# A change to a kernel

A Trainium2 kernel in Tile. Each change is traced through the code before it is run; then its result is given, and at the end why.

## The inputs

From the reference program:

~~~python
D_MODEL = 1024
BATCH = 1
SEQ = 512
DEPTH = 1
SSM_GROUP = 16
SSM_WIDTH = D_MODEL // 2
SSM_GROUPS = SSM_WIDTH // SSM_GROUP
SSM_STATE = 64
CONV_WIDTH = D_MODEL
CONV_K = 3
D_FF = 4 * D_MODEL
NORM_EPS = 1e-6
DT_MIN = 1e-3
DT_MAX = 1e-1
SPLIT_SIZES = (SSM_WIDTH, CONV_WIDTH, CONV_WIDTH, CONV_WIDTH, D_MODEL, D_MODEL)
IN_COLS = sum(SPLIT_SIZES)
SPLIT_POINTS = tuple(int(v) for v in np.cumsum(SPLIT_SIZES)[:-1])
CTX_LEN = 256
GRID_W = 64
MIX_W = D_MODEL
F_W = MIX_W // 2
F_GROUPS = 4
F_GROUP_W = F_W // F_GROUPS
DN_W = MIX_W - F_W
DN_HEADS = 4
DK = DN_W // DN_HEADS
DV = DN_W // DN_HEADS
QK_W = DN_HEADS * DK
V_W = DN_HEADS * DV
CONV_CH = 2 * QK_W + V_W
W_IN = F_W + CONV_CH + V_W + 4 * DN_HEADS
CHUNK = 64
N_GROUPS = 4
EXPERTS_PER_GROUP = 8
N_EXPERTS = N_GROUPS * EXPERTS_PER_GROUP
TOP_K = 2
D_EXPERT = D_MODEL // 2
MOE_BLOCK = 128
EPS = 1e-6
_drawn_inputs = setup_inputs
def setup_inputs(seed=0):
    out = dict(first_inputs(seed))
    for name, value in second_inputs(seed + 1).items():
        if name != "x":
            out[name + "_2"] = value
    return out
def setup_inputs(seed=0):
    import zlib
    import numpy as np
    out = dict(_drawn_inputs(seed))
    spreads = {}
    factors = {'lam_re': 64.0,
     'lam_im': 30.208,
     'log_dt': 28.752,
     'ssm_b_re': 39.779,
     'ssm_b_im': 31.544,
     'ssm_c_re': 38.712,
     'ssm_c_im': 40.552,
     'conv_b': 4.546,
     'norm_mlp_g': 2.725,
     'ctx_2': 5.347,
     'c_ctx_2': 8.0,
     'b_mod_2': 4.131,
     'norm1_g_2': 7.313,
     'onorm_g_2': 8.0,
     'norm2_g_2': 4.418,
     'b_group_2': 8.0,
     'b_router_2': 25.938,
     'final_g_2': 8.456}
    for name, (base, spread) in spreads.items():
        noise = np.random.default_rng([zlib.crc32(name.encode()), seed]).standard_normal(out[name].shape)
        drawn = base * np.exp(spread * noise) if base else spread * noise
        out[name] = __import__('jax').numpy.asarray(drawn.astype(out[name].dtype))
    for name, factor in factors.items():
        out[name] = (out[name] * factor).astype(out[name].dtype)
    return out
~~~

## The kernel

This version passes the check below. Parts that the changes do not touch are left out, as marked.

~~~python
import math
import numpy as np
from contextlib import ExitStack
import concourse.bass as bass
from concourse import mybir
F32 = mybir.dt.float32
F32R = mybir.dt.float32r
I32 = mybir.dt.int32
AF = mybir.ActivationFunctionType
ALU = mybir.AluOpType
PSUM = bass.MemoryType.PSUM
P = 128
D = 1024
T = 512
# ... lines 15 to 21 stand in the diff
    f32 = np.float32
    p = np.arange(P)
    q = p % 64
    j64 = np.arange(64)
    j32 = np.arange(32)
    parts = {}
    parts["ident"] = np.eye(P)
    same = (p[:, None] // 64) == (p[None, :] // 64)
    parts["triF"] = same & (p[:, None] <= p[None, :])
    parts["triB"] = same & (p[:, None] >= p[None, :])
    parts["same"] = same
    parts["triS"] = p[:, None] < p[None, :]
    parts["mS0"] = j64[None, :] < q[:, None]
    parts["mS1"] = j64[None, :] > q[:, None]
    parts["mI0"] = j64[None, :] >= q[:, None]
    parts["mI1"] = j64[None, :] <= q[:, None]
    r = p % 32
    parts["i32"] = j32[None, :] == r[:, None]
    for s in (1, 2, 4, 8, 16):
        up = ((r[:, None] // (2 * s)) == (j32[None, :] // (2 * s))) \
            & ((r[:, None] // s) % 2 == 0) & ((j32[None, :] // s) % 2 == 1)
        lo = ((r[:, None] // (2 * s)) == (j32[None, :] // (2 * s))) \
            & ((r[:, None] // s) % 2 == 1) & ((j32[None, :] // s) % 2 == 0)
        if s == 1:
            parts["l1_0"], parts["l1_1"] = -1.0 * lo, -1.0 * up
        else:
# ... lines 48 to 54 stand in the diff
        cols += v.shape[1]
    out["c_pack"] = np.concatenate([v.astype(f32) for v in parts.values()], 1)
    sel = np.zeros((8, 8, P), f32)
    for i in range(8):
        sel[i, i] = 1.0
    out["c_sel"] = sel.reshape(8, 8 * P)
    def cs(num, den):
        a = 2 * np.pi * ((num % den).astype(np.float64)) / den
        return np.cos(a).astype(f32), np.sin(a).astype(f32)
    c, s = cs(p[:, None] * p[None, :], P)
    out["c_dft1"] = np.concatenate([c, s], 1)
    t = np.arange(256)
    d2 = np.zeros((P, 2, 2, 2, 256), f32)
    for par in range(2):
        c, s = cs(t[:, None] * (2 * t[None, :] + par), T)
# ... lines 70 to 75 left out
class Kern:
    def __init__(self, tc, es, ins):
        self.tc, self.nc, self.es, self.ins = tc, tc.nc, es, ins
        self.n = 0
        self.fillers = []
    def nm(self, s):
        self.n += 1
        return f"{s}_{self.n}"
    def pool(self, name, bufs=1, space=None, es=None, **kw):
        es = es or self.es
        if space is None:
            return es.enter_context(self.tc.tile_pool(name=name, bufs=bufs, **kw))
        return es.enter_context(self.tc.tile_pool(name=name, bufs=bufs, space=space, **kw))
# ... lines 89 to 99 left out
    def weights(self, w, r0, kt, c0, cols):
        nc = self.nc
        W = self.wp.tile([P, 8, 256], F32, tag="w", bufs=2, name=self.nm("w"))
        nc.sync.dma_start(
            W[:, :kt, :cols], w[r0:r0 + kt * P, c0:c0 + cols].rearrange("(k p) c -> p k c", p=P))
        for c in range(0, cols, P):
            H = self.wp.tile([P, 8, P], F32R, tag="wh", bufs=2, name=self.nm("wh"))
            L = self.wp.tile([P, 8, P], F32R, tag="wl", bufs=2, name=self.nm("wl"))
            nc.scalar.copy(H[:, :kt], W[:, :kt, c:c + P])
            self.lsub.tensor_sub(L[:, :kt], W[:, :kt, c:c + P], f(H[:, :kt]))
            yield H, L
    def acc3(self, ps, H, L, aH, aL, kt, sl=slice(None)):
        nc = self.nc
        for k in range(kt):
            nc.tensor.matmul(ps, H[:, k], aH[:, k, sl], start=(k == 0), stop=False)
            nc.tensor.matmul(ps, H[:, k], aL[:, k, sl], start=False, stop=False)
        for k in range(kt):
            nc.tensor.matmul(ps, L[:, k], aH[:, k, sl], start=False, stop=(k == kt - 1))
    def dense(self, w, aH, aL, consume, c0, ncols, r0=0, kt=8, fill=0):
        m = 0
        for c in range(c0, c0 + ncols, 256):
            for H, L in self.weights(w, r0, kt, c, 256):
                ps = self.pp.tile([P, T], F32, tag="acc", bufs=3, name=self.nm("acc"))
# ... lines 123 to 126 left out
    def split(self, src, H, L):
        self.nc.scalar.copy(H, src)
        self.nc.vector.tensor_sub(L, src, f(H))
    def rsqrt(self, out, v, w, q, scale, eps):
        nc = self.nc
        nc.vector.tensor_scalar(w, v, scale, eps, op0=ALU.mult, op1=ALU.add)
# ... lines 133 to 137 left out
    def exp_small(self, pool, out, x, shape, tag):
        nc = self.nc
        k = pool.tile(shape, F32, tag=tag + "k", name=self.nm("ek"))
        r = pool.tile(shape, F32, tag=tag + "r", name=self.nm("er"))
        x0 = pool.tile(shape, F32, tag=tag + "x", name=self.nm("ex"))
        ki = pool.tile(shape, I32, tag=tag + "i", name=self.nm("ei"))
# ... lines 144 to 161 left out
    def setup(self):
        nc = self.nc
        ins = self.ins
        self.cp = self.pool("const")
        self.wes = ExitStack()
        self.es.enter_context(self.wes)
        self.wp = self.pool("wts", es=self.wes, side="right")
        self.pp = self.pool("ps", space=PSUM, es=self.ppes)
        self.lsub = nc.vector
        pk = self.cp.tile([P, ins["c_pack"].shape[1]], F32, name="pk")
        nc.scalar.dma_start(pk, ins["c_pack"])
        self.c = {k: pk[:, o:o + n] for k, (o, n) in COFF.items()}
        self.ident = self.c["ident"]
        self.ones = self.cp.tile([P, P], F32, name="ones")
        nc.vector.memset(self.ones, 1.0)
        tes = ExitStack()
        tp = self.pool("setup", es=tes)
        rows = [("b_in", 44), ("norm_mix_g", 8), ("conv_b", 8), ("conv_w", 24), ("norm_mlp_g", 8),
# ... lines 180 to 185 left out
        for name, n in rows:
            a = ins[name]
            while len(a.shape) > 2:
                a = a[0]
            if len(a.shape) == 2:
# ... lines 191 to 201 left out
        pt = self.pp.tile([P, T], F32, tag="tp", bufs=1, name=self.nm("tp"))
        nc.tensor.transpose(pt[:, :32], lr, self.ident[:32, :32])
        nc.vector.tensor_copy(self.lam, pt[:, :32])
# ... lines 205 to 208 left out
        for nm_, o, n in (("group", 0, 4), ("router", 4, 32)):
            nc.scalar.dma_start(self.wr[:, :, o:o + n], ins[f"w_{nm_}_2"][0].rearrange("(k p) c -> p k c", p=P))
            nc.scalar.dma_start(self.br[:, o:o + n], ins[f"b_{nm_}_2"].to_broadcast([P, n]))
    def transpose(self, out, in_, eng=None):
        nc = self.nc
        pt = self.pp.tile([P, T], F32, tag="tp", bufs=1, name=self.nm("tp"))
        nc.tensor.transpose(pt[:, :P], in_, self.ident)
        (eng or nc.vector).tensor_copy(out, pt[:, :P])
    def load_rows(self, ap, tag, pool=None):
        xt = (pool or self.ap_).tile([P, 4, D], F32, tag=tag, name=self.nm("xt"))
        for t in range(4):
            (self.nc.sync, self.nc.scalar)[t % 2].dma_start(xt[:, t], ap[t * P:(t + 1) * P, :])
        return xt
    def to_cols(self, xt, take):
        for k in range(KD):
            pt = self.pp.tile([P, T], F32, tag="acc", bufs=3, name=self.nm("acc"))
            for t in range(4):
                self.nc.tensor.transpose(pt[:, t * P:(t + 1) * P], xt[:, t, k * P:(k + 1) * P], self.ident)
            take(k, pt)
    def load_x(self, ap):
        nc = self.nc
        ss, rr, rw, rq = (self.cp.tile([P, 4], F32, name="x" + n) for n in ("ss", "rr", "rw", "rq"))
        xt = self.load_rows(ap, "D")
        for t in range(4):
            sq = self.a2.tile([P, D], F32, tag="F", name=f"sq{t}")
            nc.scalar.activation(sq, xt[:, t], AF.Square, accum_out=ss[:, t:t + 1])
        self.rsqrt(rr, ss, rw, rq, 1.0 / D, 1e-6)
        xn = self.ap_.tile([P, 4, D], F32, tag="E", name="xn")
        for t in range(4):
            nc.vector.tensor_scalar(xn[:, t], xt[:, t], rr[:, t:t + 1], None, op0=ALU.mult)
        g = self.v["norm_mix_g"]
        def take(k, pt):
            nc.scalar.activation(self.aH[:, k], pt, AF.Copy, scale=g[:, k:k + 1])
            nc.vector.scalar_tensor_tensor(
                self.aL[:, k], pt, g[:, k:k + 1], f(self.aH[:, k]), op0=ALU.mult, op1=ALU.subtract)
        self.to_cols(xn, take)
    def s5_prep(self, kp, sp):
        nc, ins = self.nc, self.ins
# ... lines 247 to 250 left out
        ldt, dt, mag, th, k, r, x2, s4, c4, tmp = (t(n) for n in
            ("ldt", "dt", "mag", "th", "kk", "rr", "x2", "s4", "c4", "tmp"))
        for g2 in range(2):
            src = ins["log_dt"][0].rearrange("(j g) -> g j", g=2)[g2:g2 + 1, :]
            nc.scalar.dma_start(ldt[64 * g2:64 * g2 + 64, :], src.to_broadcast([64, 16]))
        V = nc.vector
# ... lines 257 to 261 left out
        V.tensor_scalar(k, k, MAGIC, None, op0=ALU.subtract)
# ... lines 263 to 269 left out
        V.tensor_scalar(q, r, 0.25, None, op0=ALU.mult)
# ... lines 271 to 275 left out
        V.scalar_tensor_tensor(s4, s4, 1.0, q, op0=ALU.add, op1=ALU.mult)
# ... lines 277 to 281 left out
        V.tensor_scalar(c4, c4, 1.0, None, op0=ALU.add)
# ... lines 283 to 312 left out
        V.tensor_tensor(fa, abB, f(ph).unsqueeze(2).broadcast_to(FS), op=ALU.mult)
        V.tensor_scalar(fb, fa, MAGIC, MAGIC, op0=ALU.add, op1=ALU.subtract)
        V.tensor_sub(fa, fa, fb)
        V.tensor_tensor(fb, abB, pl.unsqueeze(2).broadcast_to(FS), op=ALU.mult)
# ... lines 317 to 353 left out
    def s5(self, sp, u, zH, zL):
        nc = self.nc
        V, G = nc.vector, nc.gpsimd
        S = [P, T]
        def t(tag, bufs=1):
            return sp.tile(S, F32, tag=tag, bufs=bufs, name=self.nm(tag))
        st = {}
        for j in range(16):
# ... lines 362 to 368 left out
            sn, cs = t("sn", 2), t("cs", 2)
# ... lines 370 to 387 left out
            zr, zi = m2, m4
# ... lines 389 to 415 left out
    def block1(self):
        nc, ins = self.nc, self.ins
        V, A = nc.vector, nc.scalar
        B = [P, KD, T]
# ... lines 420 to 428 left out
        xH, xL = self.aH, self.aL
# ... lines 430 to 444 left out
        cH = ap_.tile(B, F32R, tag="D", name="cH")
        cL = ap_.tile(B, F32R, tag="E", name="cL")
        cw, cb = self.v["conv_w"], self.v["conv_b"]
# ... lines 448 to 490 left out
            s = tp.tile([P, T], F32, tag="sg", bufs=2, name=self.nm("sg"))
# ... lines 492 to 498 left out
        mH = ap_.tile(B, F32R, tag="D", name="mH")
        mL = ap_.tile(B, F32R, tag="E", name="mL")
        def take_gs(m, ps):
            s = tp.tile([P, T], F32, tag="sg", bufs=2, name=self.nm("sg"))
# ... lines 503 to 510 left out
        self.hT = hT = hp.tile(B, F32, tag="hT", name="hT")
# ... lines 512 to 525 left out
                s = tp.tile([P, T], F32, tag="sg", bufs=2, name=self.nm("sg"))
# ... lines 527 to 533 left out
        xp = self.pool("ctxk", es=fes)
# ... lines 535 to 537 left out
            fH = ap_.tile(B, F32R, tag="D", name=self.nm("fH"))
            fL = ap_.tile(B, F32R, tag="E", name=self.nm("fL"))
            def take_f(m, ps):
                r = tp.tile([P, T], F32, tag="sg", bufs=2, name=self.nm("sg"))
# ... lines 542 to 546 left out
                ps = self.pp.tile([P, T], F32, tag="acc", bufs=3, name=self.nm("acc"))
                nc.tensor.matmul(ps, self.ones, sq, start=True, stop=True)
                w = tp.tile([P, T], F32, tag="sg", bufs=2, name=self.nm("sg"))
# ... lines 550 to 552 left out
                s = tp.tile([P, T], F32, tag="sg", bufs=2, name=self.nm("sg"))
# ... lines 554 to 560 left out
                            s = tp.tile([P, T], F32, tag="sg", bufs=2, name=self.nm("sg"))
# ... lines 562 to 570 left out
        nc, ins = self.nc, self.ins
# ... lines 572 to 600 left out
    def mod(self):
        nc, ins = self.nc, self.ins
        with ExitStack() as es:
            mp = self.pool("mod", es=es)
# ... lines 605 to 608 left out
            pt = self.pp.tile([P, T], F32, tag="tp", bufs=1, name=self.nm("tp"))
# ... lines 610 to 620 left out
            for n in range(3):
# ... lines 622 to 632 left out
                rows = mp.tile([P, 512], F32, tag="rows", bufs=1, name=self.nm("rows"))
# ... lines 634 to 637 left out
                pt = self.pp.tile([P, T], F32, tag="tp", bufs=1, name=self.nm("tp"))
# ... lines 639 to 645 left out
    def gates(self, dp, aH, aL, nt):
        nc = self.nc
        V, A = nc.vector, nc.scalar
        S = [P, nt, 8]
        ps = self.pp.tile([P, T], F32, tag="acc", bufs=3, name=self.nm("acc"))
        for t in range(nt):
            o = ps[:, 16 * t:16 * t + 16]
            sl = slice(t * P, (t + 1) * P)
# ... lines 654 to 657 left out
        pv = ps[:, :16 * nt].rearrange("p (t c) -> p t c", c=16)
        def t_(n):
            return dp.tile(S, F32, tag=n, name=self.nm(n))
# ... lines 661 to 666 left out
        A.activation(e, e, AF.Ln, bias=1.0)
        V.scalar_tensor_tensor(g, gx, 0.0, e, op0=ALU.max, op1=ALU.add)
        V.tensor_tensor(g, g, self.ea.unsqueeze(1).broadcast_to(S), op=ALU.mult)
        V.tensor_scalar(g, g, -1.0, None, op0=ALU.mult)
        return beta, g
    def delta(self, dp, nt, kT, k_tok, v_tok, beta, g, qT, Sb, fresh, E, oT):
        nc = self.nc
        V, A, M = nc.vector, nc.scalar, nc.tensor
# ... lines 675 to 679 left out
        def t_(tag, shape, dt=F32, bufs=1):
            return dp.tile(shape, dt, tag=tag, bufs=bufs, name=self.nm(tag))
        def q_(name):
            return self.pp.tile([P, T], F32, tag="q", bufs=4, name=self.nm(name))
        c = self.c
        S8 = [P, nt, 8]
        ps = q_("gc")
# ... lines 687 to 695 left out
        V.tensor_tensor(egl, gl_ps, gc, op=ALU.subtract)
# ... lines 697 to 700 left out
        pt = self.pp.tile([P, T], F32, tag="tp", bufs=1, name=self.nm("tp"))
# ... lines 702 to 709 left out
        for hd in range(8):
# ... lines 711 to 715 left out
            for par in range(2):
                sl = slice(64 * par, 64 * par + 64)
# ... lines 718 to 727 left out
        A.activation(Zf, Zf, AF.Exp, scale=-1.0)
        Zv = Z.rearrange("p (d h) t j -> p d (h t) j", d=2)
        def pairs(aT, bT, out, mask, scale):
            for b in range(banks):
                ps = q_("kk")
                for h in range(b * hpb, (b + 1) * hpb):
                    for t in range(nt):
                        for par in range(2):
                            o = ps[64 * par:64 * par + 64, ((h - b * hpb) * nt + t) * 64:][:, :64]
                            sl = slice(t * P + 64 * par, t * P + 64 * par + 64)
                            M.matmul(o, aT[:, h, sl], bT[:, h, sl], start=True, stop=True,
                                     tile_position=(0, 64 * par), skip_group_check=True)
                hs = slice(b * hpb * nt, (b + 1) * hpb * nt)
# ... lines 741 to 754 left out
        D, Dt, Pq = inv[:, 0], inv[:, 1], inv[:, 2]
        for q in range(4):
            sl = slice(32 * q, 32 * q + 32)
# ... lines 758 to 763 left out
        V.tensor_tensor(Df, Df, i32b, op=ALU.add)
        V.transpose(Dt.rearrange("p d a j -> p (d a j)"), D.rearrange("p d a j -> p (d a j)"))
        nb2 = (2 * HT * 32) // 512
        def small(lhs, rhs, name):
            res = [q_(name) for _ in range(nb2)]
            for i in range(2 * HT):
                d, a = divmod(i, HT)
                for q in range(4):
                    sl = slice(32 * q, 32 * q + 32)
# ... lines 773 to 796 left out
        for q in range(4):
            sl = slice(32 * q, 32 * q + 32)
            V.tensor_copy(U[sl, :, :, 32 * (q % 2):32 * (q % 2) + 32], Dt[sl])
        for step in range(2):
            res = [q_("cp") for _ in range(nb2)]
            for i in range(2 * HT):
                d, a = divmod(i, HT)
                for par in range(2):
# ... lines 805 to 807 left out
                    if step == 0:
                        lhs, rhs, rows = m[src, d, a, 32 * d:32 * d + 32], Dt[src, d, a], src
                    else:
                        lhs, rhs, rows = D[dst, d, a], Pq[dst, d, a], dst
                    M.matmul(res[b][dst, o:o + 32], lhs, rhs, start=True, stop=True,
                             tile_position=(rows.start, dst.start), skip_group_check=True)
            for d in range(2):
                for par in range(2):
                    dst = slice(64 * par + 32 * d, 64 * par + 32 * d + 32)
                    for b in range(nb2):
# ... lines 818 to 820 left out
                        pv = res[b].rearrange("p (a j) -> p a j", j=32)[dst, lo - b * 16:hi - b * 16]
# ... lines 822 to 836 left out
        for h in range(4):
            for par in range(2):
                sl = slice(64 * par, 64 * par + 64)
# ... lines 840 to 854 left out
        if oT is not None:
            oT = oT()
        S = None if fresh else Sb[0]
        vb = t_("m", [P, nt, 512])
        for r in range(nch):
            fc = {0: r, 1: nch - 1 - r}
            es = t_("egr", [P, 4], bufs=2)
            for d in range(2):
                t, par = divmod(fc[d], 2)
                sl = slice(64 * par, 64 * par + 64)
                V.tensor_copy(es[sl], egl[sl, t, 4 * d:4 * d + 4])
            vn = self.pp.tile([P, T], F32, tag="tp", bufs=1, name=self.nm("vn"))
            for d in range(2):
                t, par = divmod(fc[d], 2)
                sl = slice(64 * par, 64 * par + 64)
# ... lines 870 to 873 left out
            if S is not None:
                for h in range(4):
                    hv = slice(h * P, (h + 1) * P)
                    for d in range(2):
                        t, par = divmod(fc[d], 2)
                        sl = slice(64 * par, 64 * par + 64)
# ... lines 880 to 888 left out
            for d in range(2):
                t, par = divmod(fc[d], 2)
                sl = slice(64 * par, 64 * par + 64)
# ... lines 892 to 903 left out
            if qT is not None:
                for d in range(2):
                    t, par = divmod(fc[d], 2)
                    sl = slice(64 * par, 64 * par + 64)
# ... lines 908 to 919 left out
                    pv = po[:, :256].rearrange("p (h j) -> p h j", h=4)
# ... lines 921 to 930 left out
        ps = self.pp.tile([P, T], F32, tag="tp", bufs=1, name=self.nm("tp"))
        nc.tensor.matmul(ps[:, :n], self.ones, sq, start=True, stop=True)
        self.rsqrt(rs, ps[:, :n], sq, q, 1.0, 1e-6)
        nc.vector.scalar_tensor_tensor(a, a, scale, rs, op0=ALU.mult, op1=ALU.mult)
    def tok(self, src, dst, nt, h):
        nc = self.nc
        pt = self.pp.tile([P, T], F32, tag="tp", bufs=1, name=self.nm("tp"))
# ... lines 938 to 940 left out
    def ctx_path(self, xp):
        nc, ins = self.nc, self.ins
        V, A = nc.vector, nc.scalar
# ... lines 944 to 950 left out
        xp = self.pool("ctx", es=ces)
# ... lines 952 to 966 left out
        for k in range(KD):
            pt = self.pp.tile([P, T], F32, tag="tp", bufs=1, name=self.nm("tp"))
# ... lines 969 to 977 left out
        for p_ in pads:
            V.memset(p_[:, 0:1], 0.0)
            V.memset(p_[:, n + 1:], 0.0)
        for h in range(8):
# ... lines 982 to 984 left out
            ps = self.pp.tile([P, T], F32, tag="acc", bufs=3, name=self.nm("acc"))
# ... lines 986 to 999 left out
            else:
                A.activation(o, o, AF.Silu)
                self.tok(o, v_tok, nt, h - 4)
# ... lines 1003 to 1006 left out
        with ExitStack() as des:
            dp = self.pool("cdl", es=des)
            E = dp.tile([P, 8, n], F32, name="cE")
            S1 = dp.tile([P, 8, P], F32, name="cS1")
            yield from self.delta(dp, nt, kT, k_tok, v_tok, beta, g, None, (self.S0, S1), True, E, None)
    def x_path(self):
        nc, ins = self.nc, self.ins
        V, A, M = nc.vector, nc.scalar, nc.tensor
        B = [P, KD, T]
        nt = 4
        hT, hp = self.hT, self.hp
        xp = self.pool("xp", es=self.wes, side="right")
# ... lines 1019 to 1022 left out
        x2d = self.dr.tile([P, KD, T], F32, name="x2d")
        def y_():
            return xp.tile([P, T], F32, tag="y", bufs=2, name=self.nm("y"))
        def acc_():
            return self.pp.tile([P, T], F32, tag="acc", bufs=3, name=self.nm("acc"))
# ... lines 1028 to 1030 left out
        xH = xp.tile(B, F32R, tag="B", name="hxH")
        xL = xp.tile(B, F32R, tag="C", name="hxL")
        fes = ExitStack()
        fp = self.pool("fp", es=fes)
        r1, r2, rw, rq = (fp.tile([P, T], F32, name=n) for n in ("r1", "r2", "rw", "rq"))
        ps = acc_()
        M.matmul(ps, self.ones, self.sqa, start=True, stop=True)
        self.rsqrt(r1, ps, rw, rq, 1.0 / D, 1e-6)
        ps = acc_()
        M.matmul(ps, self.ones, self.sqb, start=True, stop=True)
# ... lines 1041 to 1044 left out
        for k in range(KD):
            V.scalar_tensor_tensor(hT[:, k], hT[:, k], gF[:, k:k + 1], r1, op0=ALU.mult, op1=ALU.mult)
            y = y_()
            V.tensor_mul(y, hT[:, k], r2)
            V.tensor_scalar(y, y, G[:, k:k + 1], mx[:, k:k + 1], op0=ALU.mult, op1=ALU.add)
            self.split(y, xH[:, k], xL[:, k])
        nc.scalar.dma_start(x2d, hT)
        mxF = xp.tile([P, 2, 4, T], F32R, tag="mixF", name="mixF")
# ... lines 1053 to 1063 left out
        def take_f(m, ps):
            y = y_()
            A.copy(y, ps)
# ... lines 1067 to 1074 left out
            for b in range(2):
                p1 = acc_()
                for i in range(2):
                    sl = slice((2 * b + i) * P, (2 * b + i + 1) * P)
                    o = p1[:, 256 * i:256 * i + 256]
                    M.matmul(o, eH[:, sl], c1H, start=True, stop=False)
                    M.matmul(o, eH[:, sl], c1L, start=False, stop=False)
                    M.matmul(o, eL[:, sl], c1H, start=False, stop=True)
                pv = p1.rearrange("p (a b) -> p a b", b=256)
                A.copy(FH[:, 2 * b:2 * b + 2], pv)
                V.tensor_sub(FL[:, 2 * b:2 * b + 2], pv, f(FH[:, 2 * b:2 * b + 2]))
            p2 = acc_()
            for par in range(2):
                o = p2[:, 256 * par:256 * par + 256]
                k = 0
                for tau in range(2):
                    for cs in range(2):
                        fh = FH[:, 2 * par + tau, cs * P:(cs + 1) * P]
                        fl = FL[:, 2 * par + tau, cs * P:(cs + 1) * P]
                        M.matmul(o, fh, d2H[:, tau, par, cs], start=(k == 0), stop=False)
                        M.matmul(o, fh, d2L[:, tau, par, cs], start=False, stop=False)
                        M.matmul(o, fl, d2H[:, tau, par, cs], start=False, stop=(k == 3))
                        k += 1
            pv = p2.rearrange("p (a m) -> p m a", a=2)
            hv = mF[:, m].rearrange("p (m a) -> p m a", a=2)
            lv = mFl[:, m].rearrange("p (m a) -> p m a", a=2)
            A.activation(hv, pv, AF.Copy, scale=1.0 / 256)
            V.scalar_tensor_tensor(lv, pv, 1.0 / 256, f(hv), op0=ALU.mult, op1=ALU.subtract)
        self.dense(w, xH, xL, take_f, 0, 512)
        fes.close()
        des = ExitStack()
# ... lines 1106 to 1110 left out
        E = hp.tile([P, 8, T], F32, tag="hT", name="E")
        pad = dp.tile([P, 10, 66], F32, tag="pad", name="pad")
        nc.gpsimd.memset(pad, 0.0)
        def conv(tile_i, ps, out):
            A.copy(pad[:, 1:9, 1:65], ps.rearrange("p (a b) -> p a b", b=64))
# ... lines 1116 to 1124 left out
        def take_k(m, ps):
# ... lines 1126 to 1129 left out
            self.tok(kT[:, m], k_tok, nt, m)
# ... lines 1131 to 1135 left out
        def take_v(m, ps):
# ... lines 1137 to 1139 left out
            self.tok(y, v_tok, nt, m)
        self.dense(w, xH, xL, take_k, 1024, 512)
        beta, g = self.gates(dp, xH, xL, nt)
        self.dense(w, xH, xL, take_q, 512, 512)
        self.dense(w, xH, xL, take_v, 1536, 512)
        S1 = dp.tile([P, 8, P], F32, tag="pad", name="S1")
        late = {}
        def oT_():
            late["o"] = dp.tile([P, 4, T], F32, tag="qT", name="oT")
            return late["o"]
        self.fillers.append(self.delta(dp, nt, kT, k_tok, v_tok, beta, g, qT, (self.S0, S1), False, E, oT_))
# ... lines 1151 to 1153 left out
        self.dense(w, xH, xL, take_z, 2048, 512, fill=2)
        self.drain_fillers()
        oT = late["o"]
        mxO = xp.tile([P, 2, 4, T], F32R, tag="B", name="mixO")
        mO, mOl = mxO[:, 0], mxO[:, 1]
        on = self.v["onorm_g_2"]
        for h in range(4):
            sq, rs, q = (hp.tile([P, T], F32, tag="sq" + t, name=self.nm("on" + t)) for t in "abc")
            A.activation(sq, oT[:, h], AF.Square)
            ps = acc_()
            M.matmul(ps, self.ones, sq, start=True, stop=True)
            V.tensor_mul(oT[:, h], oT[:, h], zd[:, h])
            self.rsqrt(rs, ps, sq, q, 1.0 / P, 1e-6)
            V.scalar_tensor_tensor(rs, oT[:, h], on[:, 0:1], rs, op0=ALU.mult, op1=ALU.mult)
            self.split(rs, mO[:, h], mOl[:, h])
        des.close()
        h3 = hp.tile(B, F32, tag="hT", name="h3")
# ... lines 1171 to 1189 left out
        ps = acc_()
        M.matmul(ps, self.ones, sq, start=True, stop=True)
        r3, rw, rq = (hp.tile([P, T], F32, tag="sq" + t, name=self.nm("r3" + t)) for t in "bac")
        self.rsqrt(r3, ps, rw, rq, 1.0 / D, 1e-6)
        G2 = self.cp.tile([P, 8], F32, name="gm")
        V.tensor_scalar(G2, mx[:, 32:40], 1.0, None, op0=ALU.add)
        V.tensor_mul(G2, G2, self.v["norm2_g_2"])
        xm = xp.tile(B, F32, tag="C", name="xmT")
        for k in range(KD):
            V.tensor_mul(xm[:, k], h3[:, k], r3)
            V.tensor_scalar(xm[:, k], xm[:, k], G2[:, k:k + 1], mx[:, 24 + k:25 + k], op0=ALU.mult, op1=ALU.add)
        self.route(xm, h3)
    def route(self, xm, h3):
# ... lines 1203 to 1214 stand in the diff
        for t in range(4):
            for k in range(KD):
                M.matmul(lg_ps[:, 36 * t:36 * t + 36], xm[:, k, t * P:(t + 1) * P], self.wr[:, k],
                         start=(k == 0), stop=(k == KD - 1))
        for t in range(4):
            for hf in range(2):
                ps = self.pp.tile([P, T], F32, tag="acc", bufs=3, name=self.nm("acc"))
# ... lines 1222 to 1229 stand in the diff
                for k in range(4):
                    M.transpose(ps[:, k * P:(k + 1) * P], h3[:, 4 * hf + k, t * P:(t + 1) * P], self.ident)
                A.copy(acc[:, t, 512 * hf:512 * hf + 512], ps)
        cnt = [0]
        def t_(*shape, dt=F32):
            cnt[0] += 1
            return xp.tile([P, *shape], dt, name=f"rt{cnt[0]}")
        L = t_(4, 36)
        V.tensor_tensor(L, lg_ps[:, :144].rearrange("p (t c) -> p t c", c=36),
                        self.br.unsqueeze(1).broadcast_to([P, 4, 36]), op=ALU.add)
        X = mybir.AxisListType.X
        iota = self.c["iota"]
        def bc(a, n):
            return a.unsqueeze(2).broadcast_to([P, 4, n])
        def first_max(a, n):
            m, q, pm, oh = t_(4), t_(4, n), t_(4), t_(4, n)
            V.tensor_reduce(m, a, axis=X, op=ALU.max)
            V.tensor_tensor(q, a, bc(m, n), op=ALU.is_equal)
            V.scalar_tensor_tensor(q, q, -100.0, iota[:, :n].unsqueeze(1).broadcast_to([P, 4, n]),
                                   op0=ALU.mult, op1=ALU.add)
            V.tensor_reduce(pm, q, axis=X, op=ALU.min)
            V.tensor_tensor(oh, q, bc(pm, n), op=ALU.is_equal)
            return m, oh
        def softmax(a, m, n):
            e, s = t_(4, n), t_(4)
            V.tensor_tensor(e, a, bc(m, n), op=ALU.subtract)
            A.activation(e, e, AF.Exp)
            V.tensor_reduce(s, e, axis=X, op=ALU.add)
# ... lines 1258 to 1260 left out
        def pick(e, oh, n):
            q, s = t_(4, n), t_(4)
            V.tensor_mul(q, e, oh)
            V.tensor_reduce(s, q, axis=X, op=ALU.add)
# ... lines 1265 to 1268 left out
        el = t_(4, 4, 8)
        elg = t_(4, 8)
        ogB = og.unsqueeze(3).broadcast_to(S4)
# ... lines 1272 to 1276 left out
        e2 = t_(4, 8)
        V.scalar_tensor_tensor(e2, o1, -3e38, elg, op0=ALU.mult, op1=ALU.add)
        _, o2 = first_max(e2, 8)
        pe = softmax(elg, m1, 8)
        p1, p2 = pick(pe, o1, 8), pick(pe, o2, 8)
        den = t_(4)
        V.tensor_add(den, p1, p2)
        V.reciprocal(den, den)
        V.tensor_mul(den, den, pgt)
        V.tensor_mul(p1, p1, den)
        V.tensor_mul(p2, p2, den)
        w12, oh12 = t_(4, 8), t_(4, 8)
        V.tensor_tensor(w12, o1, bc(p1, 8), op=ALU.mult)
        V.tensor_tensor(e2, o2, bc(p2, 8), op=ALU.mult)
        V.tensor_add(w12, w12, e2)
        V.tensor_add(oh12, o1, o2)
# ... lines 1293 to 1300 stand in the diff
                M.matmul(rk[:, 32 * t:32 * t + 32], self.ones if s < t else self.c["triS"], mk[:, s],
                         start=(s == 0), stop=(s == t))
        for s in range(4):
            M.matmul(rk[:, 128:160], self.ones, mk[:, s], start=(s == 0), stop=(s == 3))
        V.scalar_tensor_tensor(self.rank, rk[:, :128].rearrange("p (t e) -> p t e", e=32), 1.0, mk,
                               op0=ALU.add, op1=ALU.mult)
        V.tensor_scalar(self.rank, self.rank, -1.0, None, op0=ALU.add)
        ov, q = t_(32), t_(32)
        V.tensor_scalar(ov, rk[:, 128:160], 64.0, None, op0=ALU.is_gt)
# ... lines 1310 to 1332 stand in the diff
                tl = wp.tile([P, 2048], F32, tag="ew", bufs=NW, name=self.nm("ew"))
                nc.sync.dma_start(tl.rearrange("p (k c) -> p k c", k=n),
# ... lines 1335 to 1427 stand in the diff
        self.ppes = ExitStack()
        self.es.enter_context(self.ppes)
        self.dr = self.pool("dram", space=bass.MemoryType.DRAM)
        self.mod5 = self.dr.tile([1, D], F32, name="mod5")
        self.setup()
        self.block1()
        self.x_path()
        self.ppes.close()
        self.moe(out)
_INS = ["x", "norm_mix_g", "w_in", "b_in", "lam_re", "lam_im", "log_dt", "ssm_b_re", "ssm_b_im", "ssm_c_re",
        "ssm_c_im", "ssm_d", "w_glu_a", "w_glu_b", "conv_w", "conv_b", "w_conv_out", "w_out", "norm_mlp_g", "w_ff1",
        "w_ff2", "norm_final_g", "c_2", "ctx_2", "c_ctx_2", "w_mod_2", "b_mod_2", "norm1_g_2", "w_in_2", "conv_w_2",
        "a_log_2", "dt_bias_2", "onorm_g_2", "w_out_2", "norm2_g_2", "w_group_2", "b_group_2", "w_router_2",
        "b_router_2", "w_gate_2", "w_up_2", "w_down_2", "final_g_2"]
_OUT = (1, T, D)
def build(tc, ins, out):
    with ExitStack() as es:
        Kern(tc, es, ins).run(out)
def kernel(**inputs):
# ... lines 1447 to 1450 left out
    arrays, ins = {}, {}
    data = {n: np.ascontiguousarray(inputs[n]) for n in _INS}
    data.update(CONSTS)
    for name, a in data.items():
        arrays[f"in_{name}_dram"] = a
        ins[name] = nc.dram_tensor(f"in_{name}_dram", a.shape, mybir.dt.from_np(a.dtype), kind="ExternalInput").ap()
# ... lines 1457 to 1461 left out
~~~

## The check

Each version is built for the chip and then run in the instruction-level simulator with its race detector on. The run must end, and the outputs must be finite and agree with the reference within bounds. A version can fail by a data race, a semaphore race, a deadlock, NaN or inf, wrong values, a read of memory that it has not written, or a refusal by the build. The simulator fills memory that was never written with NaN and refuses most reads of bytes that still belong to an earlier tile. Tile gives a tile its slot at its first write; tiles of one tag take their slots in the order in which the code first writes them, while other ready work may be reordered; a deadlock over slots is found when the kernel is built.

## Change 1, to the kernel above

~~~diff
--- before.py
+++ after.py
@@ -15,7 +15,8 @@
 KD = D // P
 MAGIC = 1.5 * 2.0 ** 23
 FILL = 1
-NW = 9
+NW = 12
+INLINE = 2
 def f(t):
     return t.bitcast(F32)
 def consts_np():
@@ -48,7 +49,8 @@
             parts[f"l{s}_0"], parts[f"l{s}_1"] = up, lo
     parts["pm"] = np.stack([(p // 16) % 2 == 0, (p // 16) % 2 == 1], 1)
     parts["ab"] = np.tile(np.concatenate([np.arange(32) * 16, np.arange(16)]), (P, 1))
-    parts["iota"] = np.tile(np.arange(64), (P, 1))
+    parts["iota"] = np.tile(np.arange(T), (P, 1))
+    parts["tok"] = np.stack([p + P * t - T for t in range(4)], 1)
     out, off, cols = {}, {}, 0
     for k, v in parts.items():
         off[k] = (cols, v.shape[1])
@@ -1203,12 +1205,15 @@
         nc, ins = self.nc, self.ins
         V, A, M = nc.vector, nc.scalar, nc.tensor
         rp = self.pool("rt")
-        self.xmH = mH = rp.tile([P, 4, D], F32R, name="xmH")
-        self.xmL = mL = rp.tile([P, 4, D], F32R, name="xmL")
+        self.xm = rp.tile([P, 4, D], F32, name="xm")
         self.acc = acc = rp.tile([P, 4, D], F32, name="x3")
         self.rank = rp.tile([P, 4, 32], F32, name="rank")
-        self.wtr = rp.tile([P, 4, 32, 2], F32R, name="wtr")
-        self.extra = rp.tile([1, 32], I32, name="extra")
+        self.vals = vals = rp.tile([P, 4, 16, 6], F32R, name="vals")
+        self.extra = rp.tile([1, 33], I32, name="extra")
+        self.idxf = rp.tile([P, 16], F32, name="idxf")
+        self.idx = rp.tile([P, 16], I32, name="idx")
+        self.wsl = rp.tile([P, 16], F32, name="wsl")
+        self.xmd = self.dr.tile([T + 1, D], F32, name="xmd")
         es = ExitStack()
         xp = self.pool("rtmp", es=es)
         lg_ps = self.pp.tile([P, T], F32, tag="tp", bufs=1, name="lg")
@@ -1222,8 +1227,11 @@
                 for k in range(4):
                     M.transpose(ps[:, k * P:(k + 1) * P], xm[:, 4 * hf + k, t * P:(t + 1) * P], self.ident)
                 cs = slice(512 * hf, 512 * hf + 512)
-                A.copy(mH[:, t, cs], ps)
-                V.tensor_sub(mL[:, t, cs], ps, f(mH[:, t, cs]))
+                A.copy(self.xm[:, t, cs], ps)
+            nc.sync.dma_start(self.xmd[t * P:(t + 1) * P, :], self.xm[:, t])
+        zr = xp.tile([1, D], F32, name="zr")
+        nc.gpsimd.memset(zr, 0.0)
+        nc.sync.dma_start(self.xmd[T:T + 1, :], zr)
         for t in range(4):
             for hf in range(2):
                 ps = self.pp.tile([P, T], F32, tag="q", bufs=4, name=self.nm("x3"))
@@ -1293,8 +1301,10 @@
         mk, wt = t_(4, 32), t_(4, 32)
         for a, b in ((mk, oh12), (wt, w12)):
             V.tensor_tensor(a.rearrange("p t (g e) -> p t g e", g=4), ogB, b.unsqueeze(2).broadcast_to(S4), op=ALU.mult)
-        V.tensor_copy(self.wtr[:, :, :, 0], wt)
-        V.tensor_sub(self.wtr[:, :, :, 1], wt, f(self.wtr[:, :, :, 0]))
+        V.tensor_copy(vals[:, :, :, 0:2], self.c["tok"].unsqueeze(2).unsqueeze(3).broadcast_to([P, 4, 16, 2]))
+        w2 = wt.rearrange("p t (a e) -> p t a e", e=2)
+        V.tensor_copy(vals[:, :, :, 2::2], w2)
+        V.tensor_sub(vals[:, :, :, 3::2], w2, f(vals[:, :, :, 2::2]))
         rk = self.pp.tile([P, T], F32, tag="q", bufs=4, name="rk")
         for t in range(4):
             for s in range(t + 1):
@@ -1310,23 +1320,47 @@
         for b in range(2, 8):
             V.tensor_scalar(q, rk[:, 128:160], 64.0 * b, None, op0=ALU.is_gt)
             V.tensor_add(ov, ov, q)
-        V.tensor_copy(self.extra, ov[0:1])
+        V.tensor_copy(self.extra[:, :32], ov[0:1])
+        V.tensor_reduce(q[0:1, 0:1], ov[0:1], axis=X, op=ALU.max)
+        V.tensor_copy(self.extra[:, 32:33], q[0:1, 0:1])
+        for p0, n in ((0, 2), (2, 14)):
+            ps = self.pp.tile([P, T], F32, tag="acc", bufs=3, name=self.nm("sl"))
+            for a in range(n):
+                oh = self.onehot(xp, p0 + a)
+                for t in range(4):
+                    M.matmul(ps[:, 6 * a:6 * a + 6], oh[:, t].rearrange("p e s -> p (e s)"), vals[:, t, p0 + a],
+                             start=(t == 0), stop=(t == 3))
+            pv = ps[:, :6 * n].rearrange("p (a c) -> p a c", c=6)
+            sl = slice(p0, p0 + n)
+            V.tensor_scalar(self.idxf[:, sl], pv[:, :, 0], float(T), None, op0=ALU.add)
+            V.tensor_copy(self.idx[:, sl], self.idxf[:, sl])
+            for i in range(2):
+                hs = slice(64 * i, 64 * i + 64)
+                V.tensor_reduce(self.wsl[hs, sl], pv[hs, :, 2 + 2 * i:4 + 2 * i], axis=X, op=ALU.add)
         es.close()
         self.wes.close()
+    def onehot(self, pool, pair):
+        oh = pool.tile([P, 4, 2, 64], F32R, tag="oh", bufs=2, name=self.nm("oh"))
+        self.nc.vector.tensor_tensor(
+            oh, self.c["iota"][:, :64].unsqueeze(1).unsqueeze(1).broadcast_to([P, 4, 2, 64]),
+            self.rank[:, :, 2 * pair:2 * pair + 2].unsqueeze(3).broadcast_to([P, 4, 2, 64]), op=ALU.is_equal)
+        return oh
     def moe(self, out):
         nc, ins, tc = self.nc, self.ins, self.tc
         V, A, M = nc.vector, nc.scalar, nc.tensor
         X = mybir.AxisListType.X
-        mp = self.pool("moe")
-        wp = self.pool("ew")
+        mp = self.pool("moe", reuse_waits="tile")
+        wp = self.pool("ew", reuse_waits="tile")
         pp = self.pool("mps", space=PSUM)
-        xH, xL, acc = self.xmH, self.xmL, self.acc
+        acc = self.acc
         wg, wu, wd = (ins[f"w_{n}_2"][0] for n in ("gate", "up", "down"))
         iota = self.c["iota"]
         m5 = mp.tile([P, D], F32, name="m5")
-        nc.scalar.dma_start(m5, self.mod5.to_broadcast([P, D]))
         fg = mp.tile([P, D], F32, name="fg")
-        nc.scalar.dma_start(fg, ins["final_g_2"].rearrange("(a d) -> a d", a=1).to_broadcast([P, D]))
+        def t_(tag, shape, dt=F32, bufs=1):
+            return mp.tile(shape, dt, tag=tag, bufs=bufs, name=self.nm(tag))
+        def p_(tag, bufs):
+            return pp.tile([P, 512], F32, tag=tag, bufs=bufs, name=self.nm(tag))
         def load(e):
             ts = []
             for w, k0, n in ((wu, 0, 4), (wg, 0, 4), (wu, 4, 4), (wg, 4, 4), (wd, 0, 2), (wd, 2, 2)):
@@ -1335,93 +1369,149 @@
                                   w[e, k0 * P:(k0 + n) * P].rearrange("(k p) c -> p k c", p=P))
                 ts.append(tl.rearrange("p (k c) -> p k c", k=n))
             return ts
-        def gather(rank, ne):
-            ns = 64 * ne
-            oh = mp.tile([P, 4, 2, 64], F32R, tag="oh", bufs=2, name=self.nm("oh"))[:, :, :ne]
-            V.tensor_tensor(oh, iota.unsqueeze(1).unsqueeze(1).broadcast_to([P, 4, ne, 64]),
-                            rank.unsqueeze(3).broadcast_to([P, 4, ne, 64]), op=ALU.is_equal)
-            xs = mp.tile([P, 8, P], F32, tag="xs", bufs=2, name=self.nm("xs"))
+        def fetch(p):
+            xt = t_("xt", [P, D], bufs=2)
+            nc.gpsimd.indirect_dma_start(
+                out=xt, out_offset=None, in_=self.xmd,
+                in_offset=bass.IndirectOffsetOnAxis(ap=self.idx[:, p:p + 1], axis=0))
+            return xt
+        def columns(xt):
+            xs = t_("xs", [P, 8, P], bufs=2)
             for hf in range(2):
-                ps = pp.tile([P, 512], F32, tag="ga", bufs=2, name=self.nm("ga"))
+                ps = p_("xt", 2)
                 for k in range(4):
                     kk = 4 * hf + k
-                    o = ps[:, k * ns:(k + 1) * ns]
-                    for t in range(4):
-                        r = oh[:, t].rearrange("p e s -> p (e s)")
-                        M.matmul(o, xH[:, t, kk * P:(kk + 1) * P], r, start=(t == 0), stop=False)
-                        M.matmul(o, xL[:, t, kk * P:(kk + 1) * P], r, start=False, stop=(t == 3))
-                A.copy(xs[:, 4 * hf:4 * hf + 4, :ns], ps[:, :4 * ns].rearrange("p (k s) -> p k s", k=4))
-            oT = mp.tile([P, T], F32R, tag="oT", bufs=2, name=self.nm("oT"))
-            pt = pp.tile([P, 512], F32, tag="tr", bufs=1, name=self.nm("tr"))
-            for t in range(4):
-                M.transpose(pt[:ns, t * P:(t + 1) * P], f(oh[:, t].rearrange("p e s -> p (e s)")), self.ident)
-            V.tensor_copy(oT[:ns], pt[:ns, :])
-            return oh, xs, oT
-        def expert(e, ws, oh, i, xs, yf):
-            pw = pp.tile([P, 512], F32, tag="tr", bufs=1, name=self.nm("tr"))
-            for t in range(4):
-                M.matmul(pw[:64, 0:2], oh[:, t, i], self.wtr[:, t, e], start=(t == 0), stop=(t == 3))
-            wsl = mp.tile([64, 1], F32, tag="wsl", bufs=2, name=self.nm("wsl"))
-            V.tensor_reduce(wsl, pw[:64, 0:2], axis=X, op=ALU.add)
-            gu = pp.tile([P, 512], F32, tag="gu", bufs=2, name=self.nm("gu"))
-            s0 = slice(64 * i, 64 * i + 64)
+                    M.transpose(ps[:, k * P:(k + 1) * P], xt[:, kk * P:(kk + 1) * P], self.ident)
+                A.copy(xs[:, 4 * hf:4 * hf + 4], ps.rearrange("p (k s) -> p k s", k=4))
+            return xs
+        def gate_up(ws, xs, s0):
+            gu = p_("gu", 2)
             for k in range(8):
                 for j in range(2):
-                    M.matmul(gu[64 * j:64 * j + 64], xs[:, k, s0], ws[2 * (k // 4) + j][:, k % 4],
+                    M.matmul(gu[64 * j:64 * j + 64], xs[:, k, s0:s0 + 64], ws[2 * (k // 4) + j][:, k % 4],
                              start=(k == 0), stop=(k == 7), tile_position=(0, 64 * j), skip_group_check=True)
-            sg = mp.tile([64, 512], F32, tag="sg", bufs=2, name=self.nm("sg"))
+            sg = t_("sg", [64, 512], bufs=2)
             A.activation(sg, gu[64:], AF.Silu)
-            hid = mp.tile([64, 512], F32, tag="hid", bufs=2, name=self.nm("hid"))
-            V.scalar_tensor_tensor(hid, gu[:64], wsl, sg, op0=ALU.mult, op1=ALU.mult)
-            pt = pp.tile([P, 512], F32, tag="tr", bufs=1, name=self.nm("tr"))
+            hid = t_("hid", [64, 512], bufs=2)
+            V.tensor_mul(hid, gu[:64], sg)
+            return hid
+        def hidden(hid):
+            pt = p_("tr", 1)
             for q in range(4):
                 M.transpose(pt[:, q * 64:(q + 1) * 64], hid[:, q * P:(q + 1) * P], self.ident[:64, :64])
-            hT = mp.tile([P, 4, 64], F32, tag="hT", bufs=2, name=self.nm("hT"))
+            hT = t_("hT", [P, 4, 64], bufs=2)
             V.tensor_copy(hT, pt[:, :256].rearrange("p (k s) -> p k s", k=4))
-            dn = pp.tile([P, 512], F32, tag="dn", bufs=1, name=self.nm("dn"))
+            return hT
+        def down(ws, hT, wsl, yf, i):
+            rows = slice(64 * i, 64 * i + 64)
+            dn = p_("dn", 1)
             for q in range(4):
                 for j in range(2):
                     M.matmul(dn[64 * j:64 * j + 64], hT[:, q], ws[4 + q // 2][:, q % 2, 512 * j:512 * j + 512],
                              start=(q == 0), stop=(q == 3), tile_position=(0, 64 * j), skip_group_check=True)
             for j in range(2):
-                A.copy(yf[64 * i:64 * i + 64, 512 * j:512 * j + 512], dn[64 * j:64 * j + 64])
-        def combine(yf, oT, ns):
+                cs = slice(512 * j, 512 * j + 512)
+                A.activation(yf[rows, cs], dn[64 * j:64 * j + 64], AF.Copy, scale=wsl)
+        def halves(yf, ns):
+            yH = t_("yH", [P, D], F32R)
+            yL = t_("yL", [P, D], F32R)
             V.tensor_mul(yf[:ns], yf[:ns], m5[:ns])
-            yH = mp.tile([P, D], F32R, tag="yH", name=self.nm("yH"))
-            yL = mp.tile([P, D], F32R, tag="yL", name=self.nm("yL"))
             A.copy(yH[:ns], yf[:ns])
             V.tensor_sub(yL[:ns], yf[:ns], f(yH[:ns]))
-            for t in range(4):
+            return yH, yL
+        def combine(oT, y, ns, ts):
+            yH, yL = y
+            for t in ts:
                 for j in range(2):
                     cs = slice(512 * j, 512 * j + 512)
-                    ps = pp.tile([P, 512], F32, tag="cb", bufs=2, name=self.nm("cb"))
+                    ps = p_("cb", 2)
                     M.matmul(ps, oT[:ns, t * P:(t + 1) * P], yH[:ns, cs], start=True, stop=False)
                     M.matmul(ps, oT[:ns, t * P:(t + 1) * P], yL[:ns, cs], start=False, stop=True)
                     V.tensor_add(acc[:, t, cs], acc[:, t, cs], ps)
-        for e in range(0, 32, 2):
-            oh, xs, oT = gather(self.rank[:, :, e:e + 2], 2)
-            yf = mp.tile([P, D], F32, tag="yf", bufs=2, name=self.nm("yf"))
-            for i in range(2):
-                ws = load(e + i)
-                expert(e + i, ws, oh, i, xs, yf)
-                nx = nc.values_load(self.extra[0:1, e + i:e + i + 1], min_val=0, max_val=7)
-                with tc.If(nx > 0):
-                    rc = mp.tile([P, 4, 1], F32, tag="rc", name=self.nm("rc"))
-                    V.tensor_copy(rc, self.rank[:, :, e + i:e + i + 1])
-                    with tc.For_i(0, nx, 1):
+        def block(e, ws, rc):
+            oh = t_("oh1", [P, 4, 64])
+            V.tensor_tensor(oh, iota[:, :64].unsqueeze(1).broadcast_to([P, 4, 64]), rc.broadcast_to([P, 4, 64]),
+                            op=ALU.is_equal)
+            xs = t_("xs1", [P, 8, 64])
+            pw = p_("tr", 1)
+            for t in range(4):
+                M.matmul(pw[:64, :6], oh[:, t], f(self.vals[:, t, e // 2]), start=(t == 0), stop=(t == 3))
+            ps = p_("xt", 2)
+            for k in range(8):
+                for t in range(4):
+                    M.matmul(ps[:, k * 64:(k + 1) * 64], self.xm[:, t, k * P:(k + 1) * P], oh[:, t],
+                             start=(t == 0), stop=(t == 3))
+            A.copy(xs, ps.rearrange("p (k s) -> p k s", k=8))
+            w1 = t_("w1", [64, 2])
+            i = e % 2
+            V.tensor_scalar(w1[:, 0:1], pw[:64, 0:1], float(T), None, op0=ALU.add)
+            V.tensor_reduce(w1[:, 1:2], pw[:64, 2 + 2 * i:4 + 2 * i], axis=X, op=ALU.add)
+            oT = t_("oT1", [64, T], F32R)
+            V.tensor_scalar(oT, iota[:64], w1[:, 0:1], None, op0=ALU.is_equal)
+            hT = hidden(gate_up(ws, xs, 0))
+            yf = t_("yf1", [64, D])
+            down(ws, hT, w1[:, 1:2], yf, 0)
+            combine(oT, halves(yf, 64), 64, range(4))
+        engs = [mybir.EngineType.PE, mybir.EngineType.DVE, mybir.EngineType.Activation]
+        xts = [fetch(0), fetch(1)]
+        nc.scalar.dma_start(m5, self.mod5.to_broadcast([P, D]))
+        nc.scalar.dma_start(fg, ins["final_g_2"].rearrange("(a d) -> a d", a=1).to_broadcast([P, D]))
+        xs = columns(xts[0])
+        late = None
+        done = None
+        for e in range(33):
+            p, i = divmod(e, 2)
+            if e < 32:
+                ws = load(e)
+                hid = gate_up(ws, xs, 64 * i)
+            if late is not None:
+                w0, h0, e0 = late
+                p0, i0 = divmod(e0, 2)
+                if i0 == 0:
+                    yf = t_("yf", [P, D], bufs=2)
+                down(w0, h0, self.wsl[64 * i0:64 * i0 + 64, p0:p0 + 1], yf, i0)
+                if i0 == 1:
+                    oT = t_("oT", [P, T], F32R, bufs=2)
+                    V.tensor_scalar(oT, iota, self.idxf[:, p0:p0 + 1], None, op0=ALU.is_equal)
+                    done = oT, halves(yf, P)
+            if e < 32:
+                late = ws, hidden(hid), e
+                if i == 1:
+                    if p + 2 < 16:
+                        xts.append(fetch(p + 2))
+                    if p + 1 < 16:
+                        xs = columns(xts[p + 1])
+                if done is not None:
+                    combine(*done, P, (0, 1) if i == 0 else (2, 3))
+                    if i == 1:
+                        done = None
+                nx = nc.values_load(self.extra[0:1, e:e + 1], engines=engs, min_val=0, max_val=7)
+                with ExitStack() as ies:
+                    for b in range(INLINE):
+                        ies.enter_context(tc.If(nx > b))
+                        rc = t_("rc", [P, 4, 1])
+                        V.tensor_scalar(rc, self.rank[:, :, e:e + 1], -64.0 * (b + 1), None, op0=ALU.add)
+                        block(e, ws, rc)
+            else:
+                combine(*done, P, range(4))
+        most = nc.values_load(self.extra[0:1, 32:33], min_val=0, max_val=7)
+        with tc.If(most > INLINE):
+            for e in range(32):
+                nx = nc.values_load(self.extra[0:1, e:e + 1], min_val=0, max_val=7)
+                with tc.If(nx > INLINE):
+                    ws = load(e)
+                    rc = t_("rc", [P, 4, 1])
+                    V.tensor_scalar(rc, self.rank[:, :, e:e + 1], -64.0 * INLINE, None, op0=ALU.add)
+                    with tc.For_i(INLINE, nx, 1):
                         V.tensor_scalar(rc, rc, -64.0, None, op0=ALU.add)
-                        oh1, xs1, oT1 = gather(rc, 1)
-                        yf1 = mp.tile([P, D], F32, tag="yf", bufs=2, name=self.nm("yf"))
-                        expert(e + i, ws, oh1, 0, xs1, yf1)
-                        combine(yf1, oT1, 64)
-            combine(yf, oT, P)
+                        block(e, ws, rc)
         ss, rr, rw, rq = (mp.tile([P, 4], F32, name="f" + n) for n in ("ss", "rr", "rw", "rq"))
         for t in range(4):
-            y = mp.tile([P, D], F32, tag="yf", bufs=2, name=self.nm("fy"))
+            y = t_("yf", [P, D], bufs=2)
             A.activation(y, acc[:, t], AF.Square, accum_out=ss[:, t:t + 1])
         self.rsqrt(rr, ss, rw, rq, 1.0 / D, 1e-6)
         for t in range(4):
-            y = mp.tile([P, D], F32, tag="yf", bufs=2, name=self.nm("fy"))
+            y = t_("yf", [P, D], bufs=2)
             V.scalar_tensor_tensor(y, acc[:, t], rr[:, t:t + 1], fg, op0=ALU.mult, op1=ALU.mult)
             (nc.sync, nc.scalar)[t % 2].dma_start(out[t * P:(t + 1) * P, :], y)
     def run(self, out):
~~~

### Trace

1. The hunks in order.
   - `NW` goes 9 to 12 and `INLINE = 2` is new.
   - `iota` widens from 64 to 512 columns and `tok` (4 columns) joins the constant pack.
   - `route` replaces `mH`/`mL`/`wtr` with `self.xm`, `vals`, `idxf`, `idx`, `wsl` and a DRAM tile `xmd` [513, 1024]. `extra` grows to 33.
   - `route` fills `xmd` by DMA, with a zero row 512 from `zr`.
   - `vals` takes token numbers and weight halves.
   - One-hot matmuls into two "acc" PSUM tiles give `idxf`, `idx`, `wsl`.
   - `moe` fetches rows by indirect DMA, splits the expert into `gate_up`/`hidden`/`down`/`halves`/`combine`, and pipelines over 33 trips. `combine` is cut into (0, 1) and (2, 3).
   - Overflow blocks run inside nested `tc.If`, and a rare loop handles blocks past 2.
   - Tags that `t_` gives in `moe`: xt, xs, sg, hid, hT, yf, oT, yH, yL, oh1, xs1, w1, oT1, yf1, rc. PSUM tags: xt 2, gu 2, tr 1, dn 1, cb 2.

2. Index arithmetic. `tok` is p + 128t - 512, so -512 to -1. An empty slot sums to 0, and adding 512 gives row 512, the zero row. A used slot gives 0 to 511. The indirect read stays within 513 rows. For pair p0, slot row 64i + s comes from `oh[:, t]` flattened as (e s). Columns 2:4 carry high and low for expert 0, and 4:6 for expert 1, matching `2 + 2 * i:4 + 2 * i`. Ranks of -1 or of 64 and up match no iota value below 64, so those tokens are absent from the first block. `iota == idxf` over 512 columns gives the scatter matrix, and 512 matches nothing. Arithmetic closes.

3. Who writes before who reads? `self.xm` gets all four t and both halves by `A.copy`. `xmd` rows 0 to 511 and row 512 are each stored by DMA. `fetch` reads `xmd` and `idx`, both Tile tiles, so their writes are tracked accesses. `idx` columns 0:2 and 2:16 are both written. `wsl` is written on both 64-row halves. `extra[:, 32:33]` is written from the reduce. Every byte has a writer.

4. PSUM space: 2 + 2 + 1 + 1 + 2 = 8 tiles of one 2 KiB bank, which equals the eight banks. The two "sl" tiles use 12 and 84 columns. The groups in one "sl" tile run one after another, each finishing before the next starts, so `first_mm` clearing bits of a finished group does no harm.

5. SBUF. `ew` is 12 x 8192 = 98304 bytes. The `moe` tags come to 64704 by their shapes and bufs, with small tiles at 32 each. `rt` is about 35168. Together that is 198176, to which the constant pack's 7264 and `ones`' 512 are added: 205952 against about 212992. Other constants stand in omitted lines, so the total cannot be formed and no finding rests on it.

6. Weight slots. `load(e)` takes six tiles of tag "ew". With 12 slots, trip e reuses those of expert e - 2. Their last readers are `down` for e - 2, in trip e - 1, and the overflow block of e - 2, in trip e - 2. Both precede `load(e)` in code order. At e = 2 the live set is experts 1 and 2, exactly 12. No cycle there.

7. The pipelined tiles with one buffer. `halves` writes:
   `yH = t_("yH", [P, D], F32R)` and `yL = t_("yL", [P, D], F32R)`, with `bufs=1` by default. Which tiles stay live across an `If`?
   - Trip 0: `late` is None, `done` is None. The overflow block of expert 0 calls `combine(oT, halves(yf, 64), 64, range(4))`, which writes and consumes its own yH. Fine.
   - Trip 1: `down` for expert 0, with i0 = 0, so no `halves`. `done` is None. The overflow block is fine again.
   - Trip 2: `down` for expert 1, i0 = 1, so `done = oT, halves(yf, P)`: yH and yL are now in their only slots. `combine(*done, P, (0, 1) if i == 0 else (2, 3))` runs with i = 0 and reads them for t = 0, 1 only. `done` is cleared only under `if i == 1`, so it stays live. Next come `tc.If(nx > 0)` and `block(2, ws, rc)`, whose `halves(yf, 64)` first-writes a second tile of tags yH and yL.
   - Trip 3: `combine(*done, P, (2, 3))` reads the trip-2 yH and yL, after the `If` in code order.

8. Can the second half of the combine move ahead of the `If`, freeing the slot? It writes `ps = p_("cb", 2)`. Tiles of one tag are first written in code order, and `block` in trip 2 first-writes its own eight "cb" tiles for `range(4)`. So trip 3's "cb" tiles must follow those in the `If`. Those in turn need the `If`'s yH, which needs the slot that trip 3's matmuls still hold. In addition, both add into `acc[:, 2]` and `acc[:, 3]`, and the later add depends on the earlier. The cycle is: the `If`'s yH write waits for the release of the trip-2 yH; that release waits for trip 3's matmuls; those wait for "cb" slots behind the `If`'s; those matmuls wait for the `If`'s yH.

9. Does run-time data avoid it? `nx` may be 0, but the `If` body is built and scheduled whatever its value, and slots are given when the kernel is built. `reuse_waits="tile"` is a pool option whose meaning no printed line gives. Its name concerns waits on reuse; it adds no second slot, and the old tile still has a later reader. The same clash arises at every even trip from 2 to 30.

10. Other tags across that `If`. `late` holds `hT` (2 bufs), and `block` takes one more hT; the one held is expert e's, and the second slot is free. `hid`, `sg` and "tr" are consumed before the `If`. `xs` uses its own tag, distinct from xs1. `oT` differs from oT1, and yf from yf1. `xt` in SBUF holds at most two fetched tiles. Only yH and yL were left shared with a live holder.

11. Weighing. The index work, row gather and weights trace correctly. The space total is uncertain but has no shown overrun. The fault in steps 7 and 8 is fixed by program order and does not depend on a schedule or on the data. The forecast is that the build finds a slot deadlock on yH/yL at the overflow block of expert 2.

Verdict before the run: it deadlocks (chance of passing: 7 in 100).

### Result

The version deadlocked.

~~~text
DeadlockException: Deadlock detected!
Tile oT_1864_13513 (needed by I-13514, InstTensorScalarPtr from kernel.py::1475) is waiting for a slot of tag 'oT' of pool 'moe' (bufs=2); all of that tag's slots are held by oT_1592_12131, oT_1728_12822.
Tile xt_1662_12479 (needed by I-12482, InstDMACopy from kernel.py::1374) is waiting for a slot of tag 'xt' of pool 'moe' (bufs=2); all of that tag's slots are held by xt_1454_11427, xt_1530_11804.
Tile hT_1480_11574 (needed by I-11498, BassTileConditionalBlock from kernel.py::1489) is waiting for a slot of tag 'hT' of pool 'moe' (bufs=2); only 1 of that tag's slots is held (by hT_1468_11484), but this control-flow block can't start until as many are free as its body uses.
Tile ew_1582_12087 (needed by I-12088, InstDMACopy from kernel.py::1368) is waiting for a slot of tag 'ew' of pool 'ew' (bufs=12); all of that tag's slots are held by ew_1458_11446, ew_1459_11448, ew_1460_11450, ew_1461_11452, ew_1462_11454, ew_1463_11456, ew_1517_11752, ew_1518_11754, ew_1519_11756, ew_1520_11758, ew_1521_11760, ew_1522_11762.
If the tiles on a line above must be live at the same time, raise bufs= for their tag or give some of them another tag.
  line 1548, in kernel: with tile.TileContext(nc) as tc:
~~~

## Trying a fix

The hT line names the root: hT_1480_11574, the first hT inside expert 0's `tc.If`, finds one of two slots held by hT_1468_11484, which `late` carries. `INLINE = 2` nests two `block` calls, each calling `hidden`, so the body uses both slots. hT_1468 is freed only by trip 1's `down`, whose "dn" tile follows the body's. The oT, xt and ew lines likely queue behind that. Step 10 missed the second block. Steps 7 and 8 hold for yH/yL, where `done` crosses every even trip's `If` from 2. A repair must keep the body off tags with a live holder. New yH/yL slots cost 8192 bytes beside step 5's 205952 total, so the block instead reuses "oh1", equal in size and already dead, and combines fp32 `yf1` directly.

~~~diff
--- before.py
+++ after.py
@@ -1396,9 +1396,9 @@
             V.tensor_mul(hid, gu[:64], sg)
             return hid
-        def hidden(hid):
+        def hidden(hid, tag="hT", bufs=2):
             pt = p_("tr", 1)
             for q in range(4):
                 M.transpose(pt[:, q * 64:(q + 1) * 64], hid[:, q * P:(q + 1) * P], self.ident[:64, :64])
-            hT = t_("hT", [P, 4, 64], bufs=2)
+            hT = t_(tag, [P, 4, 64], bufs=bufs)
             V.tensor_copy(hT, pt[:, :256].rearrange("p (k s) -> p k s", k=4))
             return hT
@@ -1421,11 +1421,11 @@
             return yH, yL
         def combine(oT, y, ns, ts):
-            yH, yL = y
             for t in ts:
                 for j in range(2):
                     cs = slice(512 * j, 512 * j + 512)
                     ps = p_("cb", 2)
-                    M.matmul(ps, oT[:ns, t * P:(t + 1) * P], yH[:ns, cs], start=True, stop=False)
-                    M.matmul(ps, oT[:ns, t * P:(t + 1) * P], yL[:ns, cs], start=False, stop=True)
+                    for n, part in enumerate(y):
+                        M.matmul(ps, oT[:ns, t * P:(t + 1) * P], part[:ns, cs],
+                                 start=(n == 0), stop=(n == len(y) - 1))
                     V.tensor_add(acc[:, t, cs], acc[:, t, cs], ps)
         def block(e, ws, rc):
@@ -1447,10 +1447,11 @@
             V.tensor_scalar(w1[:, 0:1], pw[:64, 0:1], float(T), None, op0=ALU.add)
             V.tensor_reduce(w1[:, 1:2], pw[:64, 2 + 2 * i:4 + 2 * i], axis=X, op=ALU.add)
-            oT = t_("oT1", [64, T], F32R)
+            oT = t_("oT1", [64, T])
             V.tensor_scalar(oT, iota[:64], w1[:, 0:1], None, op0=ALU.is_equal)
-            hT = hidden(gate_up(ws, xs, 0))
+            hT = hidden(gate_up(ws, xs, 0), "oh1", 1)
             yf = t_("yf1", [64, D])
             down(ws, hT, w1[:, 1:2], yf, 0)
-            combine(oT, halves(yf, 64), 64, range(4))
+            V.tensor_mul(yf, yf, m5[:64])
+            combine(oT, (yf,), 64, range(4))
         engs = [mybir.EngineType.PE, mybir.EngineType.DVE, mybir.EngineType.Activation]
         xts = [fetch(0), fetch(1)]
~~~

The body no longer takes hT, yH or yL, so neither `late` nor `done` holds a slot it needs. Its hT takes the "oh1" slot after the gather matmuls have read the one-hot, and is read by `down` before the nested block writes "oh1". Both combine operands in a block are fp32, and the tile space does not grow. The remaining risks are the unprinted constants' space and a fault in the new fetch or overflow control flow that the deadlock hid. Chance of passing: 77 in 100.

The patched version passed the check.

The run confirms that the version builds and passes with both separations in place; it was not run on a chip. It tested neither the `hT` hunk nor the `yH`/`yL` hunk alone. The try's sentence that a repair must keep the body off tags with a live holder is too strict: the message asks only for enough free slots, so a higher `bufs` for those tags would also meet it, where the space allows. The patch cures the fault and keeps the pipeline and the split combine. It gives up the block's high and low float32r halves, and a block's `hT` must now wait for the readers of `oh1`. The printed code shows no further place to mend.

## Why change 1 failed

The rule comes from the message: here, for `hT`, the control-flow block starts only when as many slots are free as its whole body uses, nested blocks included. A tile that a later trip still has to read is not released before the `If` when its reader queues behind the body for another tag's slot, as the reader of `hT` does here.

Before the change, `expert` wrote its `hT` and read it in its own "dn" matmuls ahead of the `If`. The `yH` and `yL` of the pair were written only after both of its `If`s, so no live tile of these tags crossed a body that used them.

On a chip. The build stops while the instructions are being ordered, so no program exists and nothing reaches a chip.

The trace in hindsight. The outcome was forecast by a wrong cause: steps 7 and 8 put the deadlock on `yH`/`yL` at expert 2, while the message shows `hT` stopping the first `If`.

Step 10 is false: "block takes one more hT; the one held is expert e's, and the second slot is free". The `If` holds two blocks, hence two `hT` tiles. "Only yH and yL were left shared with a live holder" falls too: `hT` was shared as well.

Step 11, "a slot deadlock on yH/yL at the overflow block of expert 2", should read `hT`, expert 0.

The `yH` clash of steps 7 and 8 follows from the code but is not named by the message, and no run tested it alone. The patched version lacks it, since its block writes neither tag.

To carry over. When a software pipeline carries a tile across a Tile `If`, count for each shared tag the slots used by the whole body, nested blocks included, against the slots left beside the live tile. Start with the first trip.
